# Routing-index and gate transposes in the expert-choice router rebased to one contraction range, with the second layer's normalised-token buffer resized

A Trainium2 kernel in Tile, reviewed for correctness before it was run.

## The reference

~~~python
import math
import jax, jax.numpy as jnp
from jax import lax
import numpy as np
D_MODEL = 1024
BATCH = 1
SEQ = 512
DEPTH = 2
CTX_LEN = 256
GRID_W = 64
N_MOD = 6
EPS = 1e-6
ATTN_HEADS = 4
HEAD_DIM = 64
ATTN_VDIM = 2 * HEAD_DIM
Q_WIDTH = ATTN_HEADS * 2 * HEAD_DIM
ATTN_WIDTH = ATTN_HEADS * ATTN_VDIM
ROPE_BASE = 10000.0
Q_BLOCK = 128
SSD_HEADDIM = 64
SSD_GROUPS = 2
SSD_HPG = 4
SSD_HEADS = SSD_GROUPS * SSD_HPG
SSD_INNER = SSD_HEADS * SSD_HEADDIM
D_STATE = 128
D_CONV = 3
CHUNK = 128
CONV_DIM = SSD_INNER + 2 * SSD_GROUPS * D_STATE
MIX_WIDTH = ATTN_WIDTH + SSD_INNER
P_IN = 2 * Q_WIDTH + ATTN_WIDTH + SSD_INNER + CONV_DIM + 2 * SSD_HEADS
N_EXPERTS = 16
EC_CAPACITY = 2
D_EXPERT = 1408
kernel_name = "hybrid_diffattn_ssd_ecmoe_dit"
def rmsnorm(x, w):
    xf = x.astype(jnp.float32)
    y = xf * lax.rsqrt(jnp.mean(xf * xf, axis=-1, keepdims=True) + EPS)
    return (y * w.astype(jnp.float32)).astype(x.dtype)
def axial_rope_tables(n):
    rows = n // GRID_W
    row = jnp.repeat(jnp.arange(rows), GRID_W)
    col = jnp.tile(jnp.arange(GRID_W), rows)
    n_freq = HEAD_DIM // 4
    inv = ROPE_BASE ** (-jnp.arange(n_freq, dtype=jnp.float32) / n_freq)
    ang = jnp.stack([row, col], axis=-1).astype(jnp.float32)[..., None] * inv
    return jnp.cos(ang), jnp.sin(ang)
def apply_rope(x, cos, sin):
    xr = x.reshape(x.shape[:-1] + (2, 2, HEAD_DIM // 4))
    x1, x2 = xr[..., 0, :], xr[..., 1, :]
    c = cos[:, None, None].astype(x.dtype)
    s = sin[:, None, None].astype(x.dtype)
    out = jnp.stack([x1 * c - x2 * s, x1 * s + x2 * c], axis=-2)
    return out.reshape(x.shape)
def split_proj(p):
    idx = [int(v) for v in np.cumsum([Q_WIDTH, Q_WIDTH, ATTN_WIDTH, SSD_INNER, CONV_DIM, SSD_HEADS])]
    return jnp.split(p, idx, axis=-1)
def diff_attend(q, k_all, v_all, lam):
    s = jnp.einsum("bqhid,bkhid->bhiqk", q, k_all).astype(jnp.float32) * (HEAD_DIM ** -0.5)
    p = jax.nn.softmax(s, axis=-1)
    w = p[:, :, 0] - lam * p[:, :, 1]
    return jnp.einsum("bhqk,bkhe->bqhe", w.astype(v_all.dtype), v_all)
def centred_dwconv(x, w, bias):
    pad = D_CONV // 2
    l = x.shape[1]
    xp = jnp.pad(x, ((0, 0), (pad, pad), (0, 0)))
    out = bias
    for tap in range(D_CONV):
        out = out + xp[:, tap:tap + l] * w[tap]
    return out
def ssd_chunked(xs, dt, a, bm, cm, h0):
    f32 = jnp.float32
    b, l, g, r, p = xs.shape
    nst = bm.shape[-1]
    nc = l // CHUNK
    dtf = dt.astype(f32)
    xdt = (xs.astype(f32) * dtf[..., None]).reshape(b, nc, CHUNK, g, r, p)
    a_cs = jnp.cumsum((dtf * a).reshape(b, nc, CHUNK, g, r), axis=2)
    bc = bm.astype(f32).reshape(b, nc, CHUNK, g, nst)
    cc = cm.astype(f32).reshape(b, nc, CHUNK, g, nst)
    tri = jnp.tril(jnp.ones((CHUNK, CHUNK), bool))[:, :, None, None]
    seg = a_cs[:, :, :, None] - a_cs[:, :, None, :]
    decay = jnp.exp(jnp.where(tri, seg, -jnp.inf))
    cb = jnp.einsum("bclgn,bcsgn->bclsg", cc, bc)
    y_diag = jnp.einsum("bclsgr,bcsgrp->bclgrp", cb[..., None] * decay, xdt)
    to_end = jnp.exp(a_cs[:, :, -1:] - a_cs)
    states = jnp.einsum("bclgn,bclgrp->bcgrpn", bc, xdt * to_end[..., None])
    chunk_decay = jnp.exp(a_cs[:, :, -1])
    def step(h, inp):
        s, d = inp
        return h * d[..., None, None] + s, h
    h_final, h_in = lax.scan(step, h0.astype(f32),
                             (jnp.moveaxis(states, 1, 0), jnp.moveaxis(chunk_decay, 1, 0)))
    h_in = jnp.moveaxis(h_in, 0, 1)
    y_off = jnp.einsum("bclgn,bcgrpn->bclgrp", cc, h_in) * jnp.exp(a_cs)[..., None]
    y = (y_diag + y_off).reshape(b, l, g, r, p)
    return y.astype(xs.dtype), h_final
def ssd_bidirectional(xs, bm, cm, dt_f, dt_b, a_f, a_b, h0_f, h0_b):
    flip = lambda t: jnp.flip(t, axis=1)
    y_f, h_f = ssd_chunked(xs, dt_f, a_f, bm, cm, h0_f)
    y_b, h_b = ssd_chunked(flip(xs), flip(dt_b), a_b, flip(bm), flip(cm), h0_b)
    return y_f + flip(y_b), h_f, h_b
def ssd_inputs(xbc, dtf, dtb, conv_w, conv_b, dt_bias_f, dt_bias_b):
    b, l, _ = xbc.shape
    xbc = jax.nn.silu(centred_dwconv(xbc, conv_w, conv_b))
    xs, bm, cm = jnp.split(xbc, [SSD_INNER, SSD_INNER + SSD_GROUPS * D_STATE], axis=-1)
    xs = xs.reshape(b, l, SSD_GROUPS, SSD_HPG, SSD_HEADDIM)
    bm = bm.reshape(b, l, SSD_GROUPS, D_STATE)
    cm = cm.reshape(b, l, SSD_GROUPS, D_STATE)
    dt_f = jax.nn.softplus(dtf + dt_bias_f).reshape(b, l, SSD_GROUPS, SSD_HPG)
    dt_b = jax.nn.softplus(dtb + dt_bias_b).reshape(b, l, SSD_GROUPS, SSD_HPG)
    return xs, bm, cm, dt_f, dt_b
def gated_group_rmsnorm(y, z, w):
    b, l = z.shape[:2]
    g = (y.reshape(b, l, SSD_INNER) * jax.nn.silu(z)).reshape(b, l, SSD_GROUPS, SSD_INNER // SSD_GROUPS)
    gf = g.astype(jnp.float32)
    gn = gf * lax.rsqrt(jnp.mean(gf * gf, axis=-1, keepdims=True) + EPS)
    return (gn.reshape(b, l, SSD_INNER) * w.astype(jnp.float32)).astype(z.dtype)
def hybrid_mixer(h, hc, cos, sin, lam_init, with_ctx_out, w_in, q_norm_w, k_norm_w,
                 lq1, lk1, lq2, lk2, subln_w, conv_w, conv_b, dt_bias_f, dt_bias_b,
                 a_log_f, a_log_b, d_skip, ssd_norm_w, w_out):
    b, n, _ = h.shape
    m = hc.shape[1]
    q, k, v, z, xbc, dtf, dtb = split_proj(h @ w_in)
    qc, kc, vc, zc, xbcc, dtfc, dtbc = split_proj(hc @ w_in)
    heads = lambda t, w: rmsnorm(t.reshape(t.shape[0], t.shape[1], ATTN_HEADS, 2, HEAD_DIM), w)
    q = apply_rope(heads(q, q_norm_w), cos, sin)
    k = apply_rope(heads(k, k_norm_w), cos, sin)
    qc = heads(qc, q_norm_w)
    kc = heads(kc, k_norm_w)
    v = v.reshape(b, n, ATTN_HEADS, ATTN_VDIM)
    vc = vc.reshape(b, m, ATTN_HEADS, ATTN_VDIM)
    f32 = jnp.float32
    lam = (jnp.exp(jnp.sum(lq1.astype(f32) * lk1.astype(f32)))
           - jnp.exp(jnp.sum(lq2.astype(f32) * lk2.astype(f32))) + lam_init)
    k_all = jnp.concatenate([kc, k], axis=1)
    v_all = jnp.concatenate([vc, v], axis=1)
    nblk = n // Q_BLOCK
    qb = jnp.moveaxis(q.reshape(b, nblk, Q_BLOCK, ATTN_HEADS, 2, HEAD_DIM), 1, 0)
    ob = lax.map(lambda qq: diff_attend(qq, k_all, v_all, lam), qb)
    o = jnp.moveaxis(ob, 0, 1).reshape(b, n, ATTN_HEADS, ATTN_VDIM)
    attn = (rmsnorm(o, subln_w) * (1.0 - lam_init)).reshape(b, n, ATTN_WIDTH)
    a_f = -jnp.exp(a_log_f.astype(f32)).reshape(SSD_GROUPS, SSD_HPG)
    a_b = -jnp.exp(a_log_b.astype(f32)).reshape(SSD_GROUPS, SSD_HPG)
    d_res = d_skip.reshape(SSD_GROUPS, SSD_HPG, 1)
    xs_c, bm_c, cm_c, dtf_c, dtb_c = ssd_inputs(xbcc, dtfc, dtbc, conv_w, conv_b, dt_bias_f, dt_bias_b)
    h0 = jnp.zeros((b, SSD_GROUPS, SSD_HPG, SSD_HEADDIM, D_STATE), f32)
    y_c, hf_c, hb_c = ssd_bidirectional(xs_c, bm_c, cm_c, dtf_c, dtb_c, a_f, a_b, h0, h0)
    xs, bm, cm, dt_f, dt_b = ssd_inputs(xbc, dtf, dtb, conv_w, conv_b, dt_bias_f, dt_bias_b)
    y, _, _ = ssd_bidirectional(xs, bm, cm, dt_f, dt_b, a_f, a_b, hf_c, hb_c)
    ssd = gated_group_rmsnorm(y + d_res * xs, z, ssd_norm_w)
    mix_lat = jnp.concatenate([attn, ssd], axis=-1) @ w_out
    if not with_ctx_out:
        return mix_lat, None
    oc = diff_attend(qc, kc, vc, lam)
    attn_c = (rmsnorm(oc, subln_w) * (1.0 - lam_init)).reshape(b, m, ATTN_WIDTH)
    ssd_c = gated_group_rmsnorm(y_c + d_res * xs_c, zc, ssd_norm_w)
    mix_ctx = jnp.concatenate([attn_c, ssd_c], axis=-1) @ w_out
    return mix_lat, mix_ctx
def expert_choice_ffn(h, w_router, w_gate, w_up, w_down):
    b, n, d = h.shape
    cap = EC_CAPACITY * n // N_EXPERTS
    aff = jax.nn.softmax(jnp.einsum("bnd,de->ben", h, w_router).astype(jnp.float32), axis=1)
    gate, idx = lax.top_k(aff, cap)
    xe = jax.vmap(lambda hb, ib: hb[ib])(h, idx)
    hid = jax.nn.silu(jnp.einsum("becd,edf->becf", xe, w_gate)) * jnp.einsum("becd,edf->becf", xe, w_up)
    ye = jnp.einsum("becf,efd->becd", hid, w_down) * gate[..., None].astype(h.dtype)
    return jax.vmap(lambda ib, yb: jnp.zeros((n, d), yb.dtype).at[ib.reshape(-1)].add(yb.reshape(-1, d)))(idx, ye)
def setup_inputs(seed: int = 0) -> dict:
    key = jax.random.key(seed)
    ks = jax.random.split(key, 32)
    f32 = jnp.float32
    L = DEPTH
    nrm = lambda k, shape, scale: jax.random.normal(k, shape, f32) * scale
    gain = lambda k, shape: 1.0 + 0.02 * jax.random.normal(k, shape, f32)
    def dt_bias(k):
        dt0 = jnp.exp(jax.random.uniform(k, (L, SSD_HEADS), f32, math.log(1e-3), math.log(1e-1)))
        return dt0 + jnp.log(-jnp.expm1(-dt0))
    return {
        "x": nrm(ks[0], (BATCH, SEQ, D_MODEL), 1.0),
        "c": nrm(ks[1], (BATCH, D_MODEL), 1.0),
        "ctx": nrm(ks[2], (BATCH, CTX_LEN, D_MODEL), 1.0),
        "c_ctx": nrm(ks[3], (D_MODEL,), 1.0),
        "w_mod": nrm(ks[4], (L, D_MODEL, N_MOD * D_MODEL), 0.5 * D_MODEL ** -0.5),
        "b_mod": nrm(ks[5], (L, N_MOD * D_MODEL), 0.02),
        "norm1_w": gain(ks[6], (L, D_MODEL)),
        "norm2_w": gain(ks[7], (L, D_MODEL)),
        "w_in": nrm(ks[8], (L, D_MODEL, P_IN), D_MODEL ** -0.5),
        "q_norm_w": gain(ks[9], (L, HEAD_DIM)),
        "k_norm_w": gain(ks[10], (L, HEAD_DIM)),
        "lambda_q1": nrm(ks[11], (L, HEAD_DIM), 0.1),
        "lambda_k1": nrm(ks[12], (L, HEAD_DIM), 0.1),
        "lambda_q2": nrm(ks[13], (L, HEAD_DIM), 0.1),
        "lambda_k2": nrm(ks[14], (L, HEAD_DIM), 0.1),
        "subln_w": gain(ks[15], (L, ATTN_VDIM)),
        "conv_w": nrm(ks[16], (L, D_CONV, CONV_DIM), D_CONV ** -0.5),
        "conv_b": nrm(ks[17], (L, CONV_DIM), 0.02),
        "dt_bias_f": dt_bias(ks[18]),
        "dt_bias_b": dt_bias(ks[19]),
        "a_log_f": jnp.log(jax.random.uniform(ks[20], (L, SSD_HEADS), f32, 1.0, 16.0)),
        "a_log_b": jnp.log(jax.random.uniform(ks[21], (L, SSD_HEADS), f32, 1.0, 16.0)),
        "d_skip": gain(ks[22], (L, SSD_HEADS)),
        "ssd_norm_w": gain(ks[23], (L, SSD_INNER)),
        "w_out": nrm(ks[24], (L, MIX_WIDTH, D_MODEL), MIX_WIDTH ** -0.5),
        "w_router": nrm(ks[25], (L, D_MODEL, N_EXPERTS), D_MODEL ** -0.5),
        "w_gate": nrm(ks[26], (L, N_EXPERTS, D_MODEL, D_EXPERT), D_MODEL ** -0.5),
        "w_up": nrm(ks[27], (L, N_EXPERTS, D_MODEL, D_EXPERT), D_MODEL ** -0.5),
        "w_down": nrm(ks[28], (L, N_EXPERTS, D_EXPERT, D_MODEL), D_EXPERT ** -0.5),
    }
def reference(x, c, ctx, c_ctx, w_mod, b_mod, norm1_w, norm2_w, w_in, q_norm_w, k_norm_w,
              lambda_q1, lambda_k1, lambda_q2, lambda_k2, subln_w, conv_w, conv_b,
              dt_bias_f, dt_bias_b, a_log_f, a_log_b, d_skip, ssd_norm_w, w_out,
              w_router, w_gate, w_up, w_down):
    n = x.shape[1]
    cos, sin = axial_rope_tables(n)
    silu_c = jax.nn.silu(c)
    silu_cc = jax.nn.silu(c_ctx)
    x_lat, x_ctx = x, ctx
    for l in range(DEPTH):
        update_ctx = l < DEPTH - 1
        lam_init = 0.8 - 0.6 * math.exp(-0.3 * l)
        mod = silu_c @ w_mod[l] + b_mod[l]
        sh1, sc1, g1, sh2, sc2, g2 = jnp.split(mod[:, None, :], N_MOD, axis=-1)
        modc = silu_cc @ w_mod[l] + b_mod[l]
        sh1c, sc1c, g1c, sh2c, sc2c, g2c = jnp.split(modc, N_MOD, axis=-1)
        h = rmsnorm(x_lat, norm1_w[l]) * (1.0 + sc1) + sh1
        hc = rmsnorm(x_ctx, norm1_w[l]) * (1.0 + sc1c) + sh1c
        mix_lat, mix_ctx = hybrid_mixer(
            h, hc, cos, sin, lam_init, update_ctx, w_in[l], q_norm_w[l], k_norm_w[l],
            lambda_q1[l], lambda_k1[l], lambda_q2[l], lambda_k2[l], subln_w[l], conv_w[l], conv_b[l],
            dt_bias_f[l], dt_bias_b[l], a_log_f[l], a_log_b[l], d_skip[l], ssd_norm_w[l], w_out[l])
        x_lat = x_lat + g1 * mix_lat
        h2 = rmsnorm(x_lat, norm2_w[l]) * (1.0 + sc2) + sh2
        x_lat = x_lat + g2 * expert_choice_ffn(h2, w_router[l], w_gate[l], w_up[l], w_down[l])
        if update_ctx:
            x_ctx = x_ctx + g1c * mix_ctx
            hc2 = rmsnorm(x_ctx, norm2_w[l]) * (1.0 + sc2c) + sh2c
            x_ctx = x_ctx + g2c * expert_choice_ffn(hc2, w_router[l], w_gate[l], w_up[l], w_down[l])
    return x_lat
_drawn_inputs = setup_inputs
def setup_inputs(seed=0):
    import zlib
    import numpy as np
    out = dict(_drawn_inputs(seed))
    spreads = {}
    factors = {'norm1_w': 5.367,
     'norm2_w': 5.394,
     'q_norm_w': 8.0,
     'k_norm_w': 8.0,
     'lambda_q1': 7.042,
     'lambda_k1': 6.441,
     'lambda_q2': 8.0,
     'lambda_k2': 8.0,
     'subln_w': 8.0,
     'conv_b': 5.767,
     'd_skip': 8.0,
     'ssd_norm_w': 8.0}
    for name, (base, spread) in spreads.items():
        noise = np.random.default_rng([zlib.crc32(name.encode()), seed]).standard_normal(out[name].shape)
        drawn = base * np.exp(spread * noise) if base else spread * noise
        out[name] = __import__('jax').numpy.asarray(drawn.astype(out[name].dtype))
    for name, factor in factors.items():
        out[name] = (out[name] * factor).astype(out[name].dtype)
    return out
~~~

## The kernel before

This version failed with a data race:

~~~text
PsumBankConflict: PSUM bank conflict (core 0): PE WRITE(sgp_4465) and the earlier PE WRITE(sgp_4465) both use PSUM bank 3, partitions 0-31, and nothing orders them: the earlier instruction is PE instruction #1373 and engine PE is only synchronized with PE instructions through #1371. PSUM collision: two Tensor Engine matmuls from different row tiles (stationary operands at SBUF partitions 0 and 32, tiling mode 32x128) write the same PSUM bank quadrant (partitions 0-127 and 0-127) without ordering. The PE array runs different row tiles of one tiling mode concurrently; on trn2 this is NRT error 1004 (PSUM_COLLISION) at 4 or more fp32 columns per matmul and silently wrong sums at 1-2 columns. Order the two with a semaphore wait, or put them on different banks. (neuron-cc's scheduler fences such pairs, in a pass concourse does not run; Tile serializes the accesses to each PSUM bank.)
Prior Instruction I-4467 :  PE Matmult out=[dt.float32@sgp_4465_set+16:[[48, 128], [1, 16]]] in=[dt.float32@ident_61_set:[[128, 16], [1, 16]], dt.float32@xrep_4453_set+128:[[256, 16], [1, 128]]] start_tensor_calc=True stop_tensor_calc=True tile_size=(32, 128) tile_position=(0, 0) 
Current Instruction I-4468 :  PE Matmult out=[dt.float32@sgp_4465_set+32:[[48, 128], [1, 16]]] in=[dt.float32@ident_61_set+4128:[[128, 16], [1, 16]], dt.float32@xrep_4453_set+8192:[[256, 16], [1, 128]]] start_tensor_calc=True stop_tensor_calc=True tile_size=(32, 128) tile_position=(32, 0)  update:S[PE_49]+=3
~~~

Parts that the change does not touch are left out, as marked.

~~~python
import math
import concourse.bass as bass
from concourse import mybir
F32 = mybir.dt.float32
BF16 = mybir.dt.bfloat16
I32 = mybir.dt.int32
U32 = mybir.dt.uint32
AF = mybir.ActivationFunctionType
OP = mybir.AluOpType
AX = mybir.AxisListType
PSUM = bass.MemoryType.PSUM
P = 128
D = 1024
KD = 8
S = 512
M = 256
T = S + M
NL = 4
NT = 6
EPS = 1e-6
NE = 16
FE = 1408
FQ = 352
HALF = [128, 128, 96]
INNER = 512
DTC = 3072
# ... lines 27 to 32 left out
class Net:
    def __init__(self, nc, tc, I, out, dump=None, depth=2):
        self.nc, self.tc, self.I, self.out = nc, tc, I, out
        self.dump_fn = dump
        self.depth = depth
    def dump(self, name, ap):
        if self.dump_fn:
            self.dump_fn(name, ap)
# ... lines 41 to 44 left out
    def pool(self, name, bufs=1, side="left", space=None, reuse=None):
# ... lines 46 to 52 left out
        return self.tc.tile_pool(name=name, bufs=bufs, **kw)
    def rsqrt(self, pool, v, n, mul, tag, rows=P):
        nc = self.nc
        m = pool.tile([P, n], F32, tag=tag + "_m", name=tag + "_m")[:rows]
        y = pool.tile([P, n], F32, tag=tag + "_y", name=tag + "_y")[:rows]
        h = pool.tile([P, n], F32, tag=tag + "_h", name=tag + "_h")[:rows]
        nc.vector.tensor_scalar(m, v, mul, EPS, op0=OP.mult, op1=OP.add)
        nc.vector.tensor_scalar(y.bitcast(I32), m.bitcast(I32), 1, None, op0=OP.arith_shift_right)
        nc.vector.tensor_scalar(y.bitcast(I32), y.bitcast(I32), -1.0, float(0x5F3759DF), op0=OP.mult, op1=OP.add)
        nc.vector.tensor_scalar(h, m, -0.5, None, op0=OP.mult)
        for _ in range(3):
            nc.vector.tensor_tensor(m, y, y, op=OP.mult)
            nc.vector.tensor_tensor(m, m, h, op=OP.mult)
            nc.vector.scalar_tensor_tensor(y, m, 1.5, y, op0=OP.add, op1=OP.mult)
        return y
    def run(self):
        nc, tc, I = self.nc, self.tc, self.I
        dt = lambda n, s: nc.dram_tensor(n, s, F32, kind="Internal").ap()
        self.xr = dt("xr", [T, D])
        self.xn2d = [dt(f"xn2d{l}", [T, D]) for l in range(2)]
        self.mixd = [dt(f"mixd{l}", [T, D]) for l in range(2)]
        self.acsd = [dt(f"acsd{l}", [NT * 16, P]) for l in range(2)]
        self.modd = dt("modd", [2, 2, 6 * D])
        self.zd = [dt(f"zd{l}", [T, INNER]) for l in range(2)]
        with self.pool("cst") as cst, self.pool("ring") as ring:
            self.cst, self.ring = cst, ring
            self.consts()
            for l in range(self.depth):
                self.mixer(l)
                self.moe(l)
    def rtile(self):
        return self.ring.tile([P, 1024], F32, tag="r", name="rt", bufs=8)
    def consts(self):
        nc, I, cst = self.nc, self.I, self.cst
        self.ident = cst.tile([P, P], F32, name="ident")
        self.triu = cst.tile([P, P], F32, name="triu")
        self.tril = cst.tile([P, P], F32, name="tril")
        self.ones = cst.tile([P, P], F32, name="ones")
        stack = cst.tile([P, P], F32, name="stack")
        self.ld(self.ident, I["k_ident"])
        nc.gpsimd.memset(self.ones, 1.0)
        nc.gpsimd.memset(stack[96:P], 0.0)
        for l in range(2):
            b = R_L * l
            rows = lambda ap: ap.rearrange("(r p) -> r p", p=P)
            self.ld(stack[b + R_N1:b + R_N1 + 8], rows(I["norm1_w"][l]))
            self.ld(stack[b + R_N2:b + R_N2 + 8], rows(I["norm2_w"][l]))
            self.ld(stack[b + R_CW:b + R_CW + 24], I["conv_w"][l].rearrange("t (r p) -> (t r) p", p=P))
            self.ld(stack[b + R_CB:b + R_CB + 8], rows(I["conv_b"][l]))
            self.ld(stack[b + R_SN:b + R_SN + 4], rows(I["ssd_norm_w"][l]))
# ... lines 103 to 107 left out
        self.cols = cst.tile([P, P], F32, name="cols")
        self.MC = cst.tile([P, 2, 2, 48], F32, name="MC")
        self.sC = cst.tile([P, KD, 32], F32, name="sC")
        with self.pool("ps0", space=PSUM) as ps, self.pool("w0", side="right") as w0:
            pt = ps.tile([P, P], F32, name="pt")
            nc.tensor.transpose(pt, stack, self.ident)
            nc.vector.tensor_copy(self.cols, pt)
            u = w0.tile([P, 16], F32, name="u")
            th = w0.tile([P, 16], F32, name="th")
# ... lines 117 to 122 left out
    def mods(self, l, rs, psp, wp):
        nc, I = self.nc, self.I
        bmod = wp.tile([12, 512], F32, tag="bmod", name="bmod")
        self.ld(bmod, I["b_mod"][l].rearrange("(b c) -> b c", c=512))
        for r in rs:
            acc = psp.tile([P, 512], F32, tag="acc", name="macc")
            for j in range(4):
                nc.tensor.matmul(acc[32 * j:32 * j + 32], self.ident[0:12, 4 * r + j:4 * r + j + 1].to_broadcast([12, 32]),
                                 bmod, start=True, stop=False, skip_group_check=True)
            for k in range(KD):
                for hf in range(2):
                    w = self.rtile()
                    self.ld(w, I["w_mod"][l, k * P:(k + 1) * P, 2048 * r + 1024 * hf:2048 * r + 1024 * hf + 1024])
                    for jj in range(2):
                        j = 2 * hf + jj
                        nc.tensor.matmul(acc[32 * j:32 * j + 32], self.sC[:, k, :], w[:, 512 * jj:512 * jj + 512],
                                         start=False, stop=k == KD - 1, skip_group_check=True)
            row = wp.tile([P, 512], F32, tag="mrow", name="mrow")
            nc.scalar.copy(row, acc)
# ... lines 142 to 144 left out
            tr = psp.tile([P, 4, 4, 32], F32, tag="tr", name="mtr")
            for c in range(4):
                nc.tensor.transpose(tr[:, c].rearrange("p j q -> p (j q)"), row[:, c * P:(c + 1) * P], self.ident)
            for s in range(2):
                nc.vector.tensor_copy(self.MC[:, l, s, 16 * r:16 * r + 16].rearrange("p (j c) -> p j c", j=4),
                                      tr[:, :, :, s].rearrange("p c j -> p j c"))
    def mixer(self, l):
# ... lines 152 to 154 left out
        with self.pool(f"lp{l}") as lp, self.pool(f"psm{l}", bufs=2, space=PSUM) as psp, self.pool(f"hp{l}") as hp:
# ... lines 156 to 160 left out
            A1 = lp.tile([P, 2, KD], F32, name="A1")
# ... lines 162 to 164 left out
            hT = hp.tile([P, KD, T], F32, name="hT")
            with self.pool(f"ssd{l}", side="right") as sp:
                with self.pool(f"p0{l}", side="right") as p1:
                    self.pre_norm(l, p1, psp, A1, hT)
                    self.dump(f"hT{l}", hT)
                with self.pool(f"p1{l}", side="right", reuse="tile") as p1:
                    self.dt_part(l, p1, sp, psp, hT)
# ... lines 172 to 178 left out
            with self.pool(f"op{l}", side="right") as op:
                self.out_proj(l, lp, op, psp, lam_init)
                self.dump(f"x1_{l}", self.xr if l == 0 else self.out)
                self.route(l, op, psp)
    def layer_params(self, l, lp, lam_init, psp):
        nc, I = self.nc, self.I
        bc = lambda ap, n: ap.to_broadcast([P, n])
        self.CW = lp.tile([P, NL + 1, 2, 64], F32, name="CW")
        self.SW = lp.tile([P, NL, 4, 64], F32, name="SW")
        self.dtb = lp.tile([P, 16], F32, name="dtb")
        self.Ab = lp.tile([P, 16], F32, name="Ab")
        self.Db = lp.tile([P, 8], F32, name="Db")
        self.nlam = lp.tile([P, 1], F32, name="nlam")
# ... lines 192 to 198 left out
        self.cw = lp.tile([P, 32], F32, name="cw")
        b = R_L * l
        nc.vector.tensor_scalar(self.cw, self.cols[:, b + R_CW:b + R_CW + 32], 0.5, None, op0=OP.mult)
        self.mn = lp.tile([P, KD], F32, name="mn")
# ... lines 203 to 205 left out
        with self.pool(f"lw{l}", side="right") as lw:
            wqk = lw.tile([P, 4, 64], F32, name="wqk")
            wsw = lw.tile([P, 4, 64], F32, name="wsw")
            cs = lw.tile([P, NL, 64], F32, name="cs")
            sn = lw.tile([P, NL, 64], F32, name="sn")
# ... lines 211 to 222 left out
            lq = lw.tile([P, 4, 64], F32, name="lq")
            for i, n in enumerate(["lambda_q1", "lambda_k1", "lambda_q2", "lambda_k2"]):
                self.ld(lq[:, i], bc(I[n][l:l + 1], 64))
            lj = lw.tile([P, 2, 64], F32, name="lj")
            l2 = lw.tile([P, 2], F32, name="l2")
# ... lines 228 to 232 left out
    def xsrc(self, l, t):
        if l == 0:
            return self.I["x"][0, t * P:(t + 1) * P] if t < NL else self.I["ctx"][0, (t - NL) * P:(t - NL + 1) * P]
        return self.xr[t * P:(t + 1) * P]
    def pre_norm(self, l, p1, psp, A1, hT):
        nc = self.nc
        for s, ts in ((1, range(NL, NT)), (0, range(NL))):
            n = len(ts)
            ss = p1.tile([P, n], F32, tag=f"ss{s}", name="ss")
            xs = []
            for i, t in enumerate(ts):
                x = p1.tile([P, D], F32, tag=f"x{t % NL}", name="xin")
                self.ld(x, self.xsrc(l, t))
                junk = p1.tile([P, D], BF16, tag="junk", name="junk")
# ... lines 247 to 251 left out
            for k in range(KD):
                tr = psp.tile([P, P * n], F32, tag="tr", name="trx")
                for i, x in enumerate(xs):
                    nc.tensor.transpose(tr[:, i * P:(i + 1) * P], x[:, k * P:(k + 1) * P], self.ident)
                nc.scalar.activation(hT[:, k, ts[0] * P:ts[0] * P + P * n], tr, AF.Identity,
                                     scale=A1[:, s, k:k + 1], bias=self.MC[:, l, s, k:k + 1])
    def dt_part(self, l, p1, sp, psp, hT):
        nc, I = self.nc, self.I
        w = p1.tile([P, KD, 32], F32, name="wdt")
        nc.gpsimd.memset(w, 0.0)
        self.ld(w[:, :, 0:16], I["w_in"][l, :, DTC:DTC + 16].rearrange("(k p) c -> p k c", p=P))
        q = p1.tile([P, T], F32, name="dtq")
        for a, b in ((S, T), (0, S)):
            acc = psp.tile([P, b - a], F32, tag="acc", name="dacc")
            for k in range(KD):
                j = k % 4
                nc.tensor.matmul(acc[32 * j:32 * j + 32], w[:, k, :], hT[:, k, a:b], start=k < 4, stop=k >= 4,
                                 skip_group_check=True)
            nc.vector.tensor_copy(q[:, a:b], acc)
        x = sp.tile([P, NT, 16], F32, name="dtx")
        for a, b in ((NL, NT), (0, NL)):
            tr = psp.tile([P, b - a, 4, 32], F32, tag="tr", name="dtr")
            for t in range(a, b):
                nc.tensor.transpose(tr[:, t - a].rearrange("p j c -> p (j c)"), q[:, t * P:(t + 1) * P], self.ident)
            nc.vector.tensor_reduce(x[:, a:b], tr[:, :, :, 0:16].rearrange("p t j c -> p t c j"), axis=AX.X, op=OP.add)
        bcol = lambda v: v[:, None, :].to_broadcast([P, NT, 16])
        nc.vector.tensor_tensor(x, x, bcol(self.dtb), op=OP.add)
        u = p1.tile([P, NT, 16], F32, name="spu")
        s = p1.tile([P, NT, 16], F32, name="sps")
        s2 = p1.tile([P, NT, 16], F32, name="sps2")
        po = p1.tile([P, NT, 16], F32, name="spp")
# ... lines 283 to 293 left out
        dt = sp.tile([P, NT, 16], F32, name="dt")
        nc.vector.scalar_tensor_tensor(dt, x, 0.0, po, op0=OP.max, op1=OP.add)
        self.dt = dt
        self.dump(f"dt{l}", dt)
        da = p1.tile([P, NT, 16], F32, name="da")
        nc.vector.tensor_tensor(da, dt, bcol(self.Ab), op=OP.mult)
        tr = psp.tile([P, 2, NT, 16], F32, tag="tr", name="acsp")
        nc.tensor.matmul(tr[:, 0, :, 0:8], self.triu, da[:, :, 0:8], start=True, stop=True, skip_group_check=True)
        nc.tensor.matmul(tr[:, 0, :, 8:16], self.tril, da[:, :, 8:16], start=True, stop=True, skip_group_check=True)
        nc.tensor.matmul(tr[:, 1], self.ones, da, start=True, stop=True, skip_group_check=True)
        self.acs = sp.tile([P, NT, 16], F32, name="acs")
        nc.vector.tensor_copy(self.acs, tr[:, 0])
        self.te = sp.tile([P, NT, 16], F32, name="te")
        nc.vector.tensor_tensor(self.te, tr[:, 1], self.acs, op=OP.subtract)
        nc.scalar.activation(self.te, self.te, AF.Exp)
        nc.vector.tensor_tensor(self.te, self.te, dt, op=OP.mult)
        self.etot = sp.tile([P, NT, 16], F32, name="etot")
        nc.scalar.activation(self.etot, tr[:, 1], AF.Exp)
        self.eacs = sp.tile([P, NT, 16], F32, name="eacs")
        nc.scalar.activation(self.eacs, self.acs, AF.Exp)
        tr = psp.tile([NT * 16, P], F32, tag="tr", name="acst")
        nc.tensor.transpose(tr, self.acs.rearrange("p c h -> p (c h)"), self.ident)
        ar = p1.tile([NT * 16, P], F32, name="acsr")
        nc.vector.tensor_copy(ar, tr)
        self.st(self.acsd[l], ar)
    def xbc(self, l, g, p1, sp, psp, hT):
        nc, I = self.nc, self.I
        XS = sp.tile([P, NT, 256], F32, tag="XS", name="XS", bufs=2)
        Bt = sp.tile([P, NT, P], F32, tag="Bt", name="Bt", bufs=2)
        Bc = sp.tile([P, T + 2], F32, tag="Bc", name="Bc", bufs=2)
        Cc = sp.tile([P, T + 2], F32, tag="Cc", name="Cc", bufs=2)
        for kind, cb in (("xs", 2 * g), ("xs", 2 * g + 1), ("B", 4 + g), ("C", 6 + g)):
# ... lines 326 to 328 left out
            acl = psp.tile([P, S], F32, tag="acc", name="xl")
# ... lines 330 to 332 left out
            xp = p1.tile([P, T + 4], F32, tag="xp", name="xp", bufs=2)
# ... lines 334 to 337 left out
            if ctx:
                acx = psp.tile([P, M], F32, tag="acc", name="xc")
# ... lines 340 to 342 left out
            u = p1.tile([P, T + 2], F32, tag="cu", name="cu", bufs=2)[:, 0:n]
            th = p1.tile([P, T + 2], F32, tag="cth", name="cth", bufs=2)[:, 0:n]
# ... lines 345 to 354 left out
            for a, b in ((NL, NT), (0, NL)):
                tr = psp.tile([P, b - a, P], F32, tag="tr", name="xtr")
                for t in range(a, b):
                    nc.tensor.transpose(tr[:, t - a], dst[:, cm0(t):cm0(t) + P], self.ident)
                if kind == "B":
                    nc.scalar.copy(Bt[:, a:b], tr)
                else:
                    nc.scalar.copy(XS[:, a:b, (cb % 2) * P:(cb % 2) * P + P], tr)
        self.dump(f"XS{l}{g}", XS)
        self.dump(f"Bt{l}{g}", Bt)
        return XS, Bt, Bc, Cc
    def ssd(self, l, g, grp, sp, psp):
# ... lines 367 to 370 left out
        H = sp.tile([P, NT, 2, 256], F32, tag="H", name="H")
        v4 = lambda ap: ap.rearrange("p (h e) -> p h e", e=64)
        v8 = lambda ap: ap.rearrange("p (d h e) -> p d h e", d=2, e=64)
        def step(dst, src, c, d, sps):
            t = sp.tile([P, 256], F32, tag="hstep", name="hstep", bufs=2)
            nc.gpsimd.tensor_tensor(v4(t), v4(src), dgh(self.etot, c)[:, d, :, None].to_broadcast([P, 4, 64]), op=OP.mult)
            nc.vector.tensor_tensor(dst, t, sps, op=OP.add)
        def state(c):
            xd = sp.tile([P, 512], F32, tag="xd", name="xd", bufs=2)
            nc.gpsimd.tensor_tensor(v8(xd), XS[:, c, None, :].rearrange("p o (h e) -> p o h e", e=64).to_broadcast([P, 2, 4, 64]),
                                    dgh(self.te, c)[:, :, :, None].to_broadcast([P, 2, 4, 64]), op=OP.mult)
            sps = psp.tile([P, 512], F32, tag="acc", name="sps")
            nc.tensor.matmul(sps, Bt[:, c], xd, start=True, stop=True)
            return sps
        s4 = state(4)
        nc.scalar.copy(H[:, 5, 0], s4[:, 0:256])
        b4 = sp.tile([P, 256], F32, tag="b4", name="b4")
# ... lines 388 to 400 left out
        Y = sp.tile([P, NT, 256], F32, tag="Y", name="Y", bufs=2)
        for c in ((4, 5, 0, 1, 2, 3) if full else range(4)):
            RB = sp.tile([P, 2, 4, P], F32, tag="RB", name="RB", bufs=2)
            src = self.acsd[l].rearrange("(c d g h) p -> c d g (h p)", c=NT, d=2, g=2)[c, :, g]
            self.ld(RB.rearrange("p d h q -> p d (h q)"), src[None].to_broadcast([P, 2, 512]))
            cb = psp.tile([P, P], F32, tag="tr", name="cb")
            nc.tensor.matmul(cb, Bc[:, cm0(c):cm0(c) + P], Cc[:, cm0(c):cm0(c) + P], start=True, stop=True)
            cbm = sp.tile([P, 2, P], F32, tag="cbm", name="cbm", bufs=2)
            nc.vector.tensor_tensor(cbm[:, 0], cb, self.triu, op=OP.mult)
            nc.vector.tensor_tensor(cbm[:, 1], cb, self.tril, op=OP.mult)
            a = dgh(self.acs, c)
            d = dgh(self.dt, c)
            tf = sp.tile([P, 4, P], F32, tag="tf", name="tf", bufs=2)
            G = sp.tile([P, 4, P], F32, tag="G", name="G", bufs=2)
# ... lines 415 to 422 left out
            yp = psp.tile([P, 256], F32, tag="tr", name="yp")
            for h in range(4):
                nc.tensor.matmul(yp[:, 64 * h:64 * h + 64], G[:, h], XS[:, c, 64 * h:64 * h + 64], start=True, stop=True,
                                 skip_group_check=True)
            yo = psp.tile([P, 512], F32, tag="acc", name="yo")
            dirs = {4: (1,), 5: (0,)}.get(c, (0, 1))
            lo, hi = 256 * dirs[0], 256 * dirs[-1] + 256
            nc.tensor.matmul(yo[:, lo:hi], Cc[:, cm0(c):cm0(c) + P],
                             H[:, c].rearrange("p d e -> p (d e)")[:, lo:hi], start=True, stop=True)
            t1 = sp.tile([P, 512], F32, tag="t1", name="t1", bufs=1)
            ea = dgh(self.eacs, c)
# ... lines 434 to 438 left out
            xD = sp.tile([P, 256], F32, tag="xD", name="xD", bufs=2)
# ... lines 440 to 443 left out
            for dd in dirs:
                nc.gpsimd.tensor_tensor(y, y, t1[:, 256 * dd:256 * dd + 256], op=OP.add)
        self.dump(f"H{l}{g}", H)
        self.dump(f"Y{l}{g}", Y if full else Y[:, 0:4])
        return Y
    def ssd_out(self, l, g, Y, sp):
        nc = self.nc
        cs = (4, 5, 0, 1, 2, 3) if l == 0 else range(4)
        ss = sp.tile([P, NT], F32, tag="yss", name="yss", bufs=2)
        n = NT if l == 0 else NL
        for c in cs:
            z = sp.tile([P, 256], F32, tag="zl", name="zl", bufs=2)
            self.ld(z, self.zd[l][c * P:(c + 1) * P, 256 * g:256 * g + 256])
            nc.vector.tensor_tensor(Y[:, c], Y[:, c], z, op=OP.mult)
            junk = sp.tile([P, 256], BF16, tag="yj", name="yj", bufs=1)
# ... lines 459 to 463 left out
    def head(self, l, h, ap, psp, hT):
# ... lines 465 to 467 left out
        qk = ap.tile([P, NT, 4, 64], F32, tag="qk", name="qk")
        V = ap.tile([P, NT, P], F32, tag="V", name="V", bufs=2)
        ss = ap.tile([P, NT, 4], F32, tag="qss", name="qss")
        if not full:
            nc.gpsimd.memset(ss, 1.0)
        for t in (4, 5, 0, 1, 2, 3):
            ctx1 = not full and t >= NL
            lo, hi = (P, 3 * P) if ctx1 else (0, 4 * P)
            acc = psp.tile([P, 512], F32, tag="acc", name="pacc")
# ... lines 477 to 482 left out
            if not ctx1:
                zt = ap.tile([P, P], F32, tag="zt", name="zt", bufs=2)
                zu = ap.tile([P, P], F32, tag="zu", name="zu", bufs=2)
# ... lines 486 to 489 left out
            sq = ap.tile([P, 4, 64], F32, tag="sq", name="sq", bufs=2)
# ... lines 491 to 493 left out
        rq = ap.tile([P, NT, 2], F32, tag="rq", name="rq", bufs=2)
        nc.vector.tensor_scalar(rq, rs[:, :, 0:2], 0.125, None, op0=OP.mult)
        nrq = ap.tile([P, NT, 2], F32, tag="nrq", name="nrq", bufs=2)
        nc.vector.tensor_scalar(nrq, rs[:, :, 0:2], -0.125, None, op0=OP.mult)
        qT = ap.tile([P, T], F32, tag="qT", name="qT", bufs=2)
        kT = ap.tile([P, T], F32, tag="kT", name="kT", bufs=2)
        hv = lambda x: x.rearrange("p a (x h f) -> p (a x) h f", x=2, h=2)
        for nm, o, dst in (("k", 2, kT), ("q", 0, qT)):
            for a, b in ((NL, NT), (0, NL)):
                if nm == "q" and a == NL and not full:
                    continue
                tr = psp.tile([P, b - a, P], F32, tag="tr", name="qtr")
                for t in range(a, b):
                    x = qk[:, t, o:o + 2]
                    r = ap.tile([P, 2, 64], F32, tag="rope", name="rope", bufs=2)
                    nc.vector.tensor_tensor(r, x, self.CW[:, min(t, NL), o // 2, None, :].to_broadcast([P, 2, 64]), op=OP.mult)
                    if t < NL:
                        r2 = ap.tile([P, 2, 64], F32, tag="rope2", name="rope2", bufs=2)
# ... lines 512 to 515 left out
                    if nm == "k":
                        nc.vector.tensor_tensor(r, r, rs[:, t, 2:4, None].to_broadcast([P, 2, 64]), op=OP.mult)
                    nc.tensor.transpose(tr[:, t - a], r.rearrange("p a d -> p (a d)"), self.ident)
                nc.scalar.copy(dst[:, a * P:b * P], tr.rearrange("p t c -> p (t c)"))
        if h == 0:
            self.dump(f"kT{l}", kT)
            self.dump(f"V{l}", V)
        n = NT if full else NL
        ob = ap.tile([P, NT, P], F32, tag="ob", name="ob", bufs=1)
        oss = ap.tile([P, NT], F32, tag="oss", name="oss", bufs=1)
# ... lines 526 to 531 left out
    def ring_w4(self, l, h, k2):
        w = self.rtile().rearrange("p (k c) -> p k c", k=2)
        for k in range(2):
            r0 = (2 * k2 + k) * P
            self.ld(w[:, k].rearrange("p (s c) -> p s c", s=4),
                    self.I["w_in"][l, r0:r0 + P, 0:2048].rearrange("p (s c) -> p s c", s=4)[:, :, P * h:P * h + P])
        return w
    def attend(self, t, ap, psp, qT, kT, V, rq, nrq, ob, oss):
# ... lines 540 to 543 left out
        sc = psp.tile([P, 2, 1024], F32, tag="sc", name="sc", bufs=1)
        for i in range(2):
            nc.tensor.matmul(sc[:, i, S:T], q(i), kT[64 * i:64 * i + 64, S:T], start=True, stop=True)
        if not ctx:
            for i in range(2):
                nc.tensor.matmul(sc[:, i, 0:S], q(i), kT[64 * i:64 * i + 64, 0:S], start=True, stop=True)
        sv = sc[:, :, T - n if ctx else 0:T]
        nm = ap.tile([P, 2], F32, tag="nm", name="nm", bufs=2)
        nc.vector.tensor_reduce(nm, sv, axis=AX.X, op=OP.max)
        nc.vector.tensor_tensor(nm, nm, nrq[:, t], op=OP.mult)
        sm = ap.tile([P, 2], F32, tag="sm", name="sm", bufs=2)
        e = [ap.tile([P, T], F32, tag=f"e{i}", name=f"e{i}", bufs=2 - i) for i in range(2)]
# ... lines 556 to 558 left out
        rr = ap.tile([P, 2], F32, tag="rr", name="rr", bufs=2)
        r2 = ap.tile([P, 1], F32, tag="rr2", name="rr2", bufs=2)
# ... lines 561 to 564 left out
        wT = ap.tile([P, NT, P], F32, tag="wT", name="wT", bufs=2)
        keys = (4, 5) if ctx else (0, 1, 2, 3, 4, 5)
        for a in range(0, len(keys), 4):
            b = min(a + 4, len(keys))
            tr = psp.tile([P, b - a, P], F32, tag="tr", name="wtr")
            for i in range(a, b):
                nc.tensor.transpose(tr[:, i - a], e[0][:, i * P:(i + 1) * P], self.ident)
            nc.scalar.copy(wT[:, a:b], tr)
        o = psp.tile([P, P], F32, tag="tr", name="po")
# ... lines 574 to 576 left out
        junk = ap.tile([P, P], BF16, tag="oj", name="oj", bufs=1)
        nc.scalar.activation(junk, ob[:, t], AF.Square, accum_out=oss[:, t:t + 1])
    def out_proj(self, l, lp, op, psp, lam_init):
# ... lines 580 to 586 left out
        self.G1 = [op.tile([P, D], F32, name=f"G1_{s}") for s in range(2)]
        for s in range(2):
            self.ld(self.G1[s], self.modd[l, s:s + 1, 2 * D:3 * D].to_broadcast([P, D]))
        A2 = self.cst.tile([P, 2, KD], F32, name=f"A2_{l}")
# ... lines 591 to 594 left out
        wr = op.tile([P, KD, NE], F32, name="wr")
        self.ld(wr, I["w_router"][l].rearrange("(k p) e -> p k e", p=P))
        wrA = op.tile([P, 2, KD, 32], F32, name="wrA")
        nc.gpsimd.memset(wrA, 0.0)
        rb = op.tile([P, 2, NE], F32, name="rb")
        for s in range(2):
            nc.vector.tensor_tensor(wrA[:, s, :, 0:NE], wr, A2[:, s, :, None].to_broadcast([P, KD, NE]), op=OP.mult)
            ps = psp.tile([P, NE], F32, tag="tr", name="rbp")
            for k in range(KD):
                nc.tensor.matmul(ps, self.MC[:, l, s, 24 + k:25 + k].to_broadcast([P, P]), wr[:, k], start=k == 0, stop=k == KD - 1)
            nc.vector.tensor_copy(rb[:, s], ps)
        self.rb = rb
        lg = psp.tile([P, 2, 1024], F32, tag="sc", name="lgp", bufs=1)
        self.lg = [lg[:, s, 0:P] for s in range(2)]
        self.rs2 = op.tile([P, NT], F32, name="rs2")
        dst = self.xr if l == 0 else self.out
        for t in ((4, 5, 0, 1, 2, 3) if l == 0 else range(4)):
            s = int(t >= NL)
            mx = op.tile([P, D], F32, tag="mixin", name="mixin", bufs=2)
            self.ld(mx, self.mixd[l][t * P:(t + 1) * P])
            x = op.tile([P, D], F32, tag="xres", name="xres", bufs=2)
            self.ld(x, self.xsrc(l, t))
            mT = op.tile([P, KD, P], F32, tag="mT", name="mT", bufs=2)
            for a in range(2):
                tr = psp.tile([P, 4, P], F32, tag="tr", name="mtr2")
                for k in range(4):
                    nc.tensor.transpose(tr[:, k], mx[:, (4 * a + k) * P:(4 * a + k + 1) * P], self.ident)
                nc.vector.tensor_tensor(mT[:, 4 * a:4 * a + 4], tr, self.mn[:, 4 * a:4 * a + 4, None].to_broadcast([P, 4, P]),
                                        op=OP.mult)
            x1 = op.tile([P, D], F32, tag="x1", name="x1", bufs=2)
            for b in range(2):
                acc = psp.tile([P, 512], F32, tag="acc", name="oacc")
# ... lines 627 to 631 left out
            junk = op.tile([P, D], BF16, tag="junk2", name="junk2")
            ss = op.tile([P, 1], F32, tag="ss2", name="ss2", bufs=2)
# ... lines 634 to 636 left out
            xT = op.tile([P, KD, P], F32, tag="xT", name="xT", bufs=2)
            for a in range(2):
                tr = psp.tile([P, 4, P], F32, tag="tr", name="xtr2")
                for k in range(4):
                    nc.tensor.transpose(tr[:, k], x1[:, (4 * a + k) * P:(4 * a + k + 1) * P], self.ident)
                nc.scalar.copy(xT[:, 4 * a:4 * a + 4], tr)
            j = t % NL
            for k in range(KD):
                nc.tensor.matmul(self.lg[s][32 * j:32 * j + 32], wrA[:, s, k], xT[:, k], start=k == 0, stop=k == KD - 1,
                                 skip_group_check=True)
            xn = op.tile([P, D], F32, tag="xn2", name="xn2", bufs=2)
            nc.vector.tensor_scalar(xn, x1, rs, None, op0=OP.mult)
            self.st(self.xn2d[l][t * P:(t + 1) * P], xn)
    def route(self, l, op, psp):
        nc, I, cst = self.nc, self.I, self.cst
        n = NT if l == 0 else NL
        lgt = op.tile([P, NT, 32], F32, name="lgt")
        for s in range(2 if l == 0 else 1):
            rows = P if s == 0 else 64
            nt = rows // 32
            sb = op.tile([P, P], F32, tag="lgs", name="lgs", bufs=2)
            nc.vector.tensor_copy(sb[0:rows], self.lg[s][0:rows])
            tr = psp.tile([P, nt, 32], F32, tag="tr", name="lgtr")
            nc.tensor.transpose(tr.rearrange("p t e -> p (t e)"), sb[0:rows], self.ident[0:rows, 0:rows])
            for t in range(nt):
                tt = t + NL * s
                nc.vector.scalar_tensor_tensor(lgt[:, tt, 0:NE], tr[:, t, 0:NE], self.rs2[:, tt:tt + 1], self.rb[:, s],
                                               op0=OP.mult, op1=OP.add)
        lg = lgt[:, 0:n, 0:NE]
        self.dump(f"lg{l}", lg)
        mx = op.tile([P, NT], F32, name="rmx")[:, 0:n]
        ex = op.tile([P, NT, NE], F32, name="rex")[:, 0:n]
        nc.vector.tensor_reduce(mx, lg, axis=AX.X, op=OP.max)
        nc.vector.tensor_tensor(ex, lg, mx[:, :, None].to_broadcast([P, n, NE]), op=OP.subtract)
        nc.scalar.activation(ex, ex, AF.Exp)
        nc.vector.tensor_reduce(mx, ex, axis=AX.X, op=OP.add)
        nc.vector.reciprocal(mx, mx)
        af = op.tile([P, NL, 48], F32, name="af")
        nc.gpsimd.memset(af, -1.0)
        nc.vector.tensor_tensor(af[:, :, 0:NE], ex[:, 0:NL], mx[:, 0:NL, None].to_broadcast([P, NL, NE]), op=OP.mult)
        if l == 0:
            nc.vector.tensor_tensor(af[:, 0:2, 32:48], ex[:, NL:NT], mx[:, NL:NT, None].to_broadcast([P, 2, NE]), op=OP.mult)
        tr = psp.tile([48, S], F32, tag="tr", name="aft")
        for j in range(NL):
            nc.tensor.transpose(tr[:, j * P:(j + 1) * P], af[:, j], self.ident)
        R = 48 if l == 0 else NE
        a0 = op.tile([48, S], F32, name="a0")
        a1 = op.tile([48, S], F32, name="a1")
        nc.vector.tensor_copy(a0, tr)
        V = op.tile([48, 64], F32, name="tkv")
        X = op.tile([48, 64], U32, name="tkx")
        cur, nxt = a0, a1
        for r in range(8):
            sl = slice(8 * r, 8 * r + 8)
            nc.vector.max(V[0:R, sl], cur[0:R])
            nc.vector.max_index(X[0:R, sl], V[0:R, sl], cur[0:R])
            if r < 7:
                nc.vector.match_replace(nxt[0:R], V[0:R, sl], cur[0:R], -1.0)
                cur, nxt = nxt, cur
        Xf = op.tile([48, 64], F32, name="tkf")
        nc.vector.tensor_copy(Xf[0:R], X[0:R])
        if l == 0:
            nc.vector.tensor_scalar(Xf[32:48], Xf[32:48], float(S), None, op0=OP.add)
        self.dump(f"tki{l}", Xf[0:R])
        ps = psp.tile([96, NE], F32, tag="tr", name="gix")
        nc.tensor.matmul(ps[0:64], Xf[0:NE], self.ident[0:NE, 0:NE], start=True, stop=True, skip_group_check=True)
        nt = 64
        if l == 0:
            nc.tensor.matmul(ps[64:96], Xf[32:48, 0:32], self.ident[32:48, 32:48], start=True, stop=True, skip_group_check=True)
            nt = 96
        self.gidx = cst.tile([96, NE], I32, name=f"gidx{l}")
        nc.vector.tensor_copy(self.gidx[0:nt], ps[0:nt])
        xr = op.tile([48, 2, 4, 32], F32, name="xrep")
        vr = op.tile([48, 2, 4, 32], F32, name="vrep")
        v2 = lambda v: v[0:R].rearrange("p (g t) -> p g t", g=2)
        for j in range(4):
            nc.vector.tensor_scalar(xr[0:R, :, j], v2(Xf), 4.0, float(j), op0=OP.mult, op1=OP.add)
            nc.vector.tensor_copy(vr[0:R, :, j], v2(V))
        ng = 3 if l == 0 else 2
        self.sidx = cst.tile([P, ng, NE], I32, name=f"sidx{l}")
        self.gate = cst.tile([P, ng, NE], F32, name=f"gate{l}")
        for src, dst, mul in ((xr, self.sidx, 1.0), (vr, self.gate, 0.5)):
            ps = psp.tile([P, ng, NE], F32, tag="tr", name="sgp")
            for g in range(ng):
                r0, gg = (0, g) if g < 2 else (32, 0)
                nc.tensor.matmul(ps[:, g], src[r0:r0 + NE, gg].rearrange("p j t -> p (j t)"), self.ident[r0:r0 + NE, r0:r0 + NE],
                                 start=True, stop=True, skip_group_check=True)
            nc.vector.tensor_scalar(dst, ps, mul, None, op0=OP.mult)
    def moe(self, l):
        nc, I, cst = self.nc, self.I, self.cst
        ng = 3 if l == 0 else 2
        nt = 32 * ng
        dst = (self.xr if l == 0 else self.out).rearrange("n (j c) -> (n j) c", c=256)
        with self.pool(f"mw{l}") as mw, self.pool(f"rb{l}", side="right") as rbp, self.pool(f"psx{l}", space=PSUM) as psp:
            G2 = [mw.tile([P, 256], F32, name=f"G2_{s}") for s in range(2)]
            A2E = mw.tile([P, KD, nt], F32, name="A2E")
            B2E = mw.tile([P, KD, nt], F32, name="B2E")
            for s, (a, b) in enumerate(((0, 64), (64, 96))[:ng - 1]):
                for j in range(4):
                    self.ld(G2[s][32 * j:32 * j + 32], self.modd[l, s:s + 1, 5 * D + 256 * j:5 * D + 256 * j + 256].to_broadcast([32, 256]))
                nc.vector.tensor_copy(A2E[:, :, a:b], self.A2[:, s, :, None].to_broadcast([P, KD, b - a]))
                nc.vector.tensor_copy(B2E[:, :, a:b], self.MC[:, l, s, 24:32, None].to_broadcast([P, KD, b - a]))
            for e in range(NE):
                xe = mw.tile([96, D], F32, tag="xe", name="xe", bufs=2)
                nc.gpsimd.indirect_dma_start(out=xe[0:nt], out_offset=None, in_=self.xn2d[l],
                                             in_offset=bass.IndirectOffsetOnAxis(ap=self.gidx[0:nt, e:e + 1], axis=0))
                xT = mw.tile([P, KD, nt], F32, tag="xeT", name="xeT", bufs=2)
                for a in range(2):
                    tr = psp.tile([P, 4, nt], F32, tag="t", name="xet", bufs=2)
                    for k in range(4):
                        nc.tensor.transpose(tr[:, k], xe[0:nt, (4 * a + k) * P:(4 * a + k + 1) * P], self.ident[0:nt, 0:nt])
                    sl = slice(4 * a, 4 * a + 4)
                    nc.vector.tensor_tensor(xT[:, sl], tr, A2E[:, sl], op=OP.mult)
                    nc.gpsimd.tensor_tensor(xT[:, sl], xT[:, sl], B2E[:, sl], op=OP.add)
                gu = [[psp.tile([P, FQ], F32, tag="gu", name="gu", bufs=6) for _ in range(2)] for _ in range(ng)]
                ws = []
                for k in range(KD):
                    w = rbp.tile([P, 2, FE], F32, tag="gw", name="gw", bufs=self.nring)
# ... lines 755 to 757 left out
                def mm(k, g):
                    for u in range(2):
                        for j in range(4):
                            nc.tensor.matmul(gu[g][u][32 * j:32 * j + 32], xT[:, k, 32 * g:32 * g + 32],
                                             ws[k][:, u, FQ * j:FQ * j + FQ], start=k == 0, stop=k == KD - 1,
                                             skip_group_check=True)
                for k in range(KD - 2):
                    for g in range(ng):
# ... lines 766 to 770 left out
                for j in range(4):
                    for s in range(3):
                        w = self.rtile() if len(wd) < 8 else mw.tile([P, 1024], F32, tag="wd", name="wd", bufs=6)
                        r0 = FQ * j + P * s
                        self.ld(w[0:HALF[s]], I["w_down"][l, e, r0:r0 + HALF[s]])
                        wd[j, s] = w
                for g in range(ng):
                    th = mw.tile([P, FQ], F32, tag="th", name="th", bufs=2)
                    nc.scalar.activation(th, gu[g][0], AF.Tanh, scale=0.5)
                    nc.vector.scalar_tensor_tensor(th, th, 1.0, gu[g][0], op0=OP.add, op1=OP.mult)
                    hid = mw.tile([P, FQ], F32, tag="hid", name="hid", bufs=2)
                    nc.vector.tensor_tensor(hid, th, gu[g][1], op=OP.mult)
                    tr = psp.tile([P, 3, P], F32, tag="t", name="hidt", bufs=2)
                    for s in range(3):
                        nc.tensor.transpose(tr[0:HALF[s], s], hid[:, P * s:P * s + HALF[s]], self.ident)
                    hT = mw.tile([P, 3, P], F32, tag="hidT", name="hidT", bufs=3)
                    nc.scalar.copy(hT[:, 0:2], tr[:, 0:2])
                    nc.scalar.copy(hT[0:96, 2], tr[0:96, 2])
                    y = psp.tile([P, 256], F32, tag="t", name="yps", bufs=2)
                    for i, (jj, s) in enumerate((jj, s) for jj in range(4) for s in range(3)):
                        n = HALF[s]
                        for j in range(4):
                            nc.tensor.matmul(y[32 * j:32 * j + 32], hT[0:n, s, 32 * jj:32 * jj + 32], wd[jj, s][0:n, 256 * j:256 * j + 256],
                                             start=i == 0, stop=i == 11, skip_group_check=True)
                    ys = mw.tile([P, 256], F32, tag="ys", name="ys", bufs=3)
                    nc.vector.scalar_tensor_tensor(ys, y, self.gate[:, g, e:e + 1], G2[int(g == 2)], op0=OP.mult, op1=OP.mult)
# ... lines 797 to 799 left out
_CONST = None
_NAMES = ["x", "c", "ctx", "c_ctx", "w_mod", "b_mod", "norm1_w", "norm2_w", "w_in", "q_norm_w", "k_norm_w",
# ... lines 802 to 818 left out
def kernel(**inputs):
# ... lines 820 to 826 left out
    I = {n: nc.dram_tensor(n, a.shape, mybir.dt.from_np(a.dtype), kind="ExternalInput").ap() for n, a in arrays.items()}
    out = nc.dram_tensor("out", (S, D), F32, kind="ExternalOutput").ap()
# ... lines 829 to 833 left out
~~~

## The change

The routing tables are turned from expert-major to token-major with matmuls against identity columns. Every such matmul now contracts over all R rows from partition 0 and picks the latent or context experts through the columns of `self.ident`, so that all writes into one PSUM bank come from the same row tile. The layer-1 copy of `xn2d` shrinks to the 512 latent rows that layer actually produces, so the gather's source holds written rows only. A debugging dump of the residual is added after each MoE.

~~~diff
--- before.py
+++ after.py
@@ -68,9 +68,9 @@
     def run(self):
         nc, tc, I = self.nc, self.tc, self.I
         dt = lambda n, s: nc.dram_tensor(n, s, F32, kind="Internal").ap()
         self.xr = dt("xr", [T, D])
-        self.xn2d = [dt(f"xn2d{l}", [T, D]) for l in range(2)]
+        self.xn2d = [dt(f"xn2d{l}", [T if l == 0 else S, D]) for l in range(2)]
         self.mixd = [dt(f"mixd{l}", [T, D]) for l in range(2)]
         self.acsd = [dt(f"acsd{l}", [NT * 16, P]) for l in range(2)]
         self.modd = dt("modd", [2, 2, 6 * D])
         self.zd = [dt(f"zd{l}", [T, INNER]) for l in range(2)]
@@ -79,8 +79,9 @@
             self.consts()
             for l in range(self.depth):
                 self.mixer(l)
                 self.moe(l)
+                self.dump(f"xr{l}", self.xr if l == 0 else self.out)
     def rtile(self):
         return self.ring.tile([P, 1024], F32, tag="r", name="rt", bufs=8)
     def consts(self):
         nc, I, cst = self.nc, self.I, self.cst
@@ -698,12 +699,12 @@
         if l == 0:
             nc.vector.tensor_scalar(Xf[32:48], Xf[32:48], float(S), None, op0=OP.add)
         self.dump(f"tki{l}", Xf[0:R])
         ps = psp.tile([96, NE], F32, tag="tr", name="gix")
-        nc.tensor.matmul(ps[0:64], Xf[0:NE], self.ident[0:NE, 0:NE], start=True, stop=True, skip_group_check=True)
+        nc.tensor.matmul(ps[0:64], Xf[0:R], self.ident[0:R, 0:NE], start=True, stop=True, skip_group_check=True)
         nt = 64
         if l == 0:
-            nc.tensor.matmul(ps[64:96], Xf[32:48, 0:32], self.ident[32:48, 32:48], start=True, stop=True, skip_group_check=True)
+            nc.tensor.matmul(ps[64:96], Xf[0:R, 0:32], self.ident[0:R, 32:48], start=True, stop=True, skip_group_check=True)
             nt = 96
         self.gidx = cst.tile([96, NE], I32, name=f"gidx{l}")
         nc.vector.tensor_copy(self.gidx[0:nt], ps[0:nt])
         xr = op.tile([48, 2, 4, 32], F32, name="xrep")
@@ -718,9 +719,9 @@
         for src, dst, mul in ((xr, self.sidx, 1.0), (vr, self.gate, 0.5)):
             ps = psp.tile([P, ng, NE], F32, tag="tr", name="sgp")
             for g in range(ng):
                 r0, gg = (0, g) if g < 2 else (32, 0)
-                nc.tensor.matmul(ps[:, g], src[r0:r0 + NE, gg].rearrange("p j t -> p (j t)"), self.ident[r0:r0 + NE, r0:r0 + NE],
+                nc.tensor.matmul(ps[:, g], src[0:R, gg].rearrange("p j t -> p (j t)"), self.ident[0:R, r0:r0 + NE],
                                  start=True, stop=True, skip_group_check=True)
             nc.vector.tensor_scalar(dst, ps, mul, None, op0=OP.mult)
     def moe(self, l):
         nc, I, cst = self.nc, self.I, self.cst
~~~

## The check

The check is the build for the chip, then a run in the instruction-level simulator with its race detector on. The run must end, and the outputs must be finite and agree with the reference within bounds. The ways it can end:

A. it passes
B. a data race: two accesses to the same memory (SBUF, PSUM or DRAM) that nothing orders, a PSUM bank conflict among them
C. a semaphore race: a wait that different increments can meet, or an increment or clear that is not ordered with a wait and can change what the wait sees
D. deadlock or hang: instructions wait on each other for ever, whether the build finds the cycle, the simulator stops, or the run times out
E. NaN or inf turns up in an output or on the way
F. wrong values: finite, but they differ from the reference by more than the check allows
G. a read of memory that was never written or still holds another tile's data, or an access out of bounds
H. the build refuses the kernel: no space, an operand or instruction that the hardware rules do not allow, or a check of the builder such as low-precision accumulation
I. the chip stops the program with an error

## The review, before the run

**Reported conflict.** In layer 0 the old `sgp` loop issued g=0 and g=1 with operands at partition 0 and g=2 at partition 32. All three write partitions 0-127 of one bank. Now every g uses `src[0:R, gg]` and `self.ident[0:R, r0:r0 + NE]`. With R=48 all three start at row 0 in one tiling mode. The Trainium skill's TensorE page says matmuls start and complete in program order, and the PSUM page's collision rule between TensorE writes concerns different row tiles. In layer 1 R=16 and ng=2, so row 0 again.

**Selection.** out[m, n] = sum over k of src[k, m]·ident[k, r0+n], which is src[r0+n, m]. With r0=0 that is experts 0-15. With r0=32 it is the context rows 32-47. `gix` uses columns 0:16 and 32:48 in the same way. Its outputs are 64 and 32 rows at partitions 0 and 64, in disjoint quadrants.

**Rows 16-31 now enter the sum with weight 0, so they must be written and finite.** `nc.gpsimd.memset(af, -1.0)` fills columns 16:32, the transposes cover 48 rows, and `a0` is copied whole. `max`, `max_index` and `match_replace` all run on `0:R`. `Xf[0:R]`, `xr[0:R]` and `vr[0:R]` are written for all 48 rows. Eight equal values of -1 may give odd indices, but even 0xFFFFFFFF converts to a finite float, and times 4 it stays finite. Zero times it is 0. Layer 1 uses only rows 0:16.

**Written bits.** Each `start=True` clears the bits of its bank and quadrants but leaves the data. The three `sgp` groups are single matmuls on disjoint 16-column ranges, so nothing accumulates. The PSUM page of the Trainium skill supports this. `tensor_scalar(dst, ps, ...)` reads the complete tile.

**Bank reuse.** `aft`, `gix`, `sgp` and `sgp` alternate over the two `tr` slots. Each next writer waits on the previous tile's vector read.

**`xn2d[1]` at [512, D].** Layer 1 stores for t in `range(4)`, 512 rows. `Xf` stays in 0..511 because the +512 is under `l == 0`. In layer 0 indices reach 767 of 768 rows. `sidx` reaches 4·767+3 = 3071 of 3072 rows. These integers are exact in fp32.

**MoE, run for the first time past the old stop.**
- PSUM: `gu` 6 plus `t` 2 makes 8 banks. `gu` tiles are made and first written in the same g, u order.
- `gu` and `y` start all contractions at row 0. Their column tiles sit in separate quadrants of one bank.
- The hidden split 128+128+96 = 352 matches `wd[jj, s][0:n]` and `hT[0:n, s]`. The unwritten rows 96-127 of chunk 2 are not read.
- `gate` and `sidx` partitions are j·32+t, matching `y[32 * j:32 * j + 32]`. The 0.5 completes the tanh form of silu.
- Each vector instruction has at most one PSUM tensor.

**DRAM order.** The scatter into `dst` is in lines not shown. Tokens within one expert and group are distinct, so rows in one DMA are unique unless equal affinities make `max_index` repeat. Different experts hit the same rows, so successive accumulates and layer 1's reads of `xr` must be serialised. The framework's tracking of the whole `dst` should do that. This is the place that deserves the least trust, along with layer 1's partial paths (`full` false), which also run for the first time.

**Build.** K=48 with M=64 or M=32 should round to 64-row tiles at row 0. The diff leaves the SBUF and PSUM pools alone, and the earlier version built with them. The added `dump` does nothing without a `dump_fn`.

**Numerics.** Arithmetic is fp32 and bf16 appears only in junk outputs. A top-k flip at rank 64/65 needs logit error near the gap between neighbouring ranks, roughly 0.05, against an expected error near 1e-4. The SSD decay exponent is in hidden lines and could overflow if it is not clamped.

Chances: A 0.66, B 0.07, C 0.01, D 0.03, E 0.03, F 0.11, G 0.04, H 0.04, I 0.01.

Forecast: A

## The result

The version passed the check.

## Why

The earlier run decides the central point. Its report names two writes into one `sgp` tile. The outputs sit at column offsets 16 and 32 with a row pitch of 48, so ng=3, layer 0. Offset 16 is g=1 and offset 32 is g=2. The old code set `r0, gg = (0, g) if g < 2 else (32, 0)` and sliced the operands at `r0`, so g=1 ran as a row tile at partition 0 and g=2 as one at partition 32. Both wrote all 128 partitions of one bank with nothing between them.

**Same row tile.** The new line contracts `src[0:R, gg]` against `self.ident[0:R, r0:r0 + NE]`. `r0` now picks columns of the identity, not partitions, so g=0, 1 and 2 all start at partition 0. The tool message speaks only of different row tiles, and that pair no longer exists. Nothing else in the change touches these writes. Rebasing only one operand would have left the partitions unmatched. Using columns `0:NE` for g=2 would have given the context group the latent experts' tokens, which are wrong values.

**Rows with weight zero.** In layer 0 the sum now runs over 48 rows, of which 16-31 belong to no expert. Zero times NaN is NaN, so they must hold finite numbers. `nc.gpsimd.memset(af, -1.0)` fills those columns, the transposes carry them into `a0`, and the top-k loop, `Xf`, `xr` and `vr` are all written over `0:R`. In layer 1, R is 16. A literal 48 in the matmul would have read rows 16-47 of that layer's `xr` and `vr`, which are never written. That version was not run.

**Three groups in one bank.** Each g is a single matmul with `start=True` on its own 16 columns. A later start clears bits and leaves the data, and no group accumulates afterwards. `nc.vector.tensor_scalar(dst, ps, mul, None, op0=OP.mult)` reads the tile after all three.

**The layer-1 gather.** `xn2d[1]` has 512 rows. Layer 1 stores t in `range(4)`, and the offset `float(S)` is added only under `l == 0`, so indices end at 511. Layer 0 keeps 768 rows and reaches 767. Resizing both layers to S would have sent the context indices past the end; that was not run.

**Past the old stop.** The pass is the first shown evidence for `sidx` and `gate`, the MoE results and all of layer 1. PSUM there is six `gu` banks and two `t` banks, eight in all.

**Not settled.** The report does not name `gix`. Its old matmuls started at partitions 0 and 32 but wrote partitions 0-63 and 64-95, which are different quadrants. No run shows that rebasing it was needed. Nor does any run show the old 768-row `xn2d[1]` failing. The scatter lines are left out above, so that the scatter writes of successive experts are ordered is known only from the pass, and what orders them is not shown. The margin of the top-k cut-offs is not shown either.

## On a chip

The Trainium skill's page "ScalarE: Activation LUTs" reports `exp` measured off by up to 165 ULP over inputs in [1,2), so affinities on a chip may differ slightly from the reference's, and a near tie at a top-k cut-off could pick another token. Nothing shown says how `max_index` treats the equal -1.0 entries of rows 16-31 on a chip; any finite result is harmless, because those rows are multiplied by zero.

## The review in hindsight

The forecast was right. The deciding step was to evaluate the `sgp` loop for both layers and find row 0 in every trip. With it went the check that the rows newly drawn into the sum are written: "`nc.gpsimd.memset(af, -1.0)` fills columns 16:32". That closed a new hazard which the rebasing brought in.

The numerics line is weaker than it reads. "A top-k flip at rank 64/65 needs logit error near the gap between neighbouring ranks, roughly 0.05, against an expected error near 1e-4" compares with a typical gap. There are 48 cut-offs: 16 latent and 16 context experts in layer 0, and 16 in layer 1. The smallest of 48 gaps would be expected tens of times below the typical one, near 0.001. The error figure of 1e-4 was not derived. With that figure the margin would be about one order of magnitude rather than more than two, and the review does not say so.

## What to carry to other kernels

When small matmuls share a PSUM bank, list the start partition of each stationary operand, the tiling mode and the output partitions: different row tiles of one tiling mode on the same bank and quadrant need an order, separate banks or quadrants, or a change to one row tile. Contracting over the full range from partition 0 and selecting through identity columns removed the conflict here, because every matmul into the bank then had the same row tile. It also draws every row into the sum, so check that rows of weight zero are written and finite in each configuration, and let the contraction range shrink where fewer rows exist.
